# A change to a kernel

A Trainium2 kernel in raw Bass. Each change is traced through the code before it is run; then its result is given, and at the end why.

## The inputs

From the reference program:

~~~python
D_MODEL = 1024
BATCH = 1
SEQ = 512
DEPTH = 2
CHUNK = 64
MIX_WIDTH = D_MODEL
ATT_HEADS = 8
ATT_HEAD_DIM = 64
ATT_WIDTH = ATT_HEADS * ATT_HEAD_DIM
LEFT_CHUNKS = 8
BAND = (LEFT_CHUNKS + 1) * CHUNK
REL_CLIP = 256
RET_HEADS = 4
RET_HEAD_DIM = 128
RET_WIDTH = RET_HEADS * RET_HEAD_DIM
SPLIT_WIDTHS = (ATT_WIDTH, ATT_WIDTH, ATT_WIDTH, ATT_WIDTH,
                RET_WIDTH, RET_WIDTH, RET_WIDTH, RET_WIDTH)
IN_WIDTH = sum(SPLIT_WIDTHS)
EPS = 1e-6
ROPE_BASE = 10000.0
NEG_INF = -1e30
DEPTH_2 = 1
D_MIX = D_MODEL
N_MIXERS = 4
GROUP_W = D_MIX // N_MIXERS
HEAD_DIM = 64
N_HEADS_GROUP = GROUP_W // HEAD_DIM
QK_SCALE = HEAD_DIM ** -0.5
POOL_WINDOWS = (2, 4, 8, 16)
POOL_CH = GROUP_W // len(POOL_WINDOWS)
MAX_WINDOW = 16
RWKV_DECAY_LORA = 64
RWKV_A_LORA = 64
RWKV_GATE_LORA = 128
RWKV_COLS = 3 * GROUP_W + RWKV_DECAY_LORA + RWKV_A_LORA + RWKV_GATE_LORA
RWKV_GN_EPS = 64e-5
GLA_GATE_LORA = 16
GLA_GATE_TAU = 16.0
GLA_COLS = 4 * GROUP_W + GLA_GATE_LORA
def setup_inputs(seed=0):
    out = dict(first_inputs(seed))
    for name, value in second_inputs(seed + 1).items():
        if name != "x":
            out[name + "_2"] = value
    return out
def setup_inputs(seed=0):
    import zlib
    import numpy as np
    out = dict(_drawn_inputs(seed))
    spreads = {}
    factors = {'rel_bias': 6.771,
     'pool_b_2': 8.0,
     'rwkv_w2_2': 2.879,
     'rwkv_k_k_2': 15.825,
     'rwkv_ln_w_2': 2.683,
     'rwkv_ln_b_2': 29.314}
    for name, (base, spread) in spreads.items():
        noise = np.random.default_rng([zlib.crc32(name.encode()), seed]).standard_normal(out[name].shape)
        drawn = base * np.exp(spread * noise) if base else spread * noise
        out[name] = __import__('jax').numpy.asarray(drawn.astype(out[name].dtype))
    for name, factor in factors.items():
        out[name] = (out[name] * factor).astype(out[name].dtype)
    return out
~~~

## The kernel

This version passes the check below. Parts that the changes do not touch are left out, as marked.

~~~python
import itertools
import math
from contextlib import ExitStack
import concourse.bass as bass
import numpy as np
from concourse import mybir
F32 = mybir.dt.float32
F32R = mybir.dt.float32r
I32 = mybir.dt.int32
ALU = mybir.AluOpType
ACT = mybir.ActivationFunctionType
AX_X = mybir.AxisListType.X
P = 128
# ... lines 14 to 16 left out
TT = SEQ // P
CHUNK = 64
# ... lines 19 to 26 left out
G = 256
# ... lines 28 to 32 left out
ORDER = (32, 16, 8, 4, 2, 1, 64, 128, 256)
HALF_E = math.exp(-0.5)
# ... lines 35 to 38 left out
FFN_NORM, MIX_NORM, LAST_NORM = (2, 4), 3, 6
# ... lines 40 to 43 left out
TIME_BEFORE = {1: 0, 2: 1, MIX_NORM: 2, 4: MIX_NORM, LAST_NORM: 4}
ATT_STEPS = [(j, q) for j in range(ATT_HEADS // 2) for q in range(TT)]
# ... lines 46 to 59 left out
MIXER = {"same_head": (0, 128), "before": (128, 64), "upto": (192, 64), "pairs": (256, 7 * 128),
         "pairs_ts": (1152, 64), "restart": (1216, 512), "chunk_pairs": (1728, 6 * 64), "chunk_ident": (2112, 64)}
N_MIXER = 2176
SHARED_BY = {}
for _sem, _names in (
# ... lines 65 to 71 stand in the diff
        ("inverse by S", "Pm,Gv,W1")):
    SHARED_BY.update((_name, _sem) for _name in _names.split(","))
class Signals:
    def __init__(self, nc, ctx, known):
        self.nc, self.ctx, self.known = nc, ctx, known
        self.sems, self.count, self.at, self.bank = {}, {}, {}, {}
    def sem(self, name):
        if self.known is None:
            name = "counting"
        if name not in self.sems:
            self.sems[name] = self.ctx.enter_context(self.nc.semaphore(name.replace(" ", "_")))
# ... lines 83 to 86 left out
    def of(self, name, *key):
        if self.known is None:
            return self.sem(name), 1
        name, value = self.known[(name, *key)]
        return self.sem(name), value
class Engine:
    def __init__(self, e, signals):
        self.e, self.signals, self.last, self.seen = e, signals, None, {}
    def up(self, name, *key, by=1):
        s, sem = self.signals, SHARED_BY.get(name, name)
        s.count[sem] = s.count.get(sem, 0) + by
        s.at[(name, *key)] = self.last = (sem, s.count[sem])
        return s.sem(sem), by
    def mark(self, name, *key):
        if self.last:
            self.signals.at[(name, *key)] = self.last
    def before(self):
        return self.signals.sem(self.last[0]), self.last[1]
    def wait_ge(self, sem, value):
        if value > self.seen.get(sem.name, 0):
            self.seen[sem.name] = value
            self.e.wait_ge(sem, value)
# ... lines 109 to 133 left out
        self.nc, self.names, self.at, self.end = nc, names, -(-at // 32) * 32, end
    def room(self, name, *shape, dt=F32):
        self.names[name] = self.names.get(name, 0) + 1
        size = -(-int(np.prod(shape)) * 4 // 32) * 32
# ... lines 138 to 142 left out
class Memory:
# ... lines 144 to 155 left out
        self.ones = stay.room("ones", P)
# ... lines 157 to 160 left out
        self.small = stay.room("small", 256)
# ... lines 162 to 166 left out
        self.squares = {}
# ... lines 168 to 171 left out
        self.banks = [ctx.enter_context(nc.psum_tensor(f"bank{i}", [P, 512], F32)) for i in range(BANKS)]
# ... lines 173 to 175 left out
        for norm, at in ((FFN_NORM[0], self.gates_at), (FFN_NORM[1], self.scores_at)):
# ... lines 177 to 198 left out
        m.inverse = r.room("inverse", SEQ)
# ... lines 200 to 214 left out
    def mixers(self, region, rotary_at, xg_at, phase_at, end):
# ... lines 216 to 219 left out
        m.lora = r.room("lora", 2, G)
        m.gla_w2 = r.room("gla_w2", G)
        m.pool_w = r.room("pool_w", 2, 64)
# ... lines 223 to 228 stand in the diff
            kq, c2 = r.room(f"kq_{name}", 2, 2, SEQ), r.room(f"c_{name}", 2, SEQ)
            k2, q2 = kq[:, 0], kq[:, 1]
            m.operands[name] = (q2, k2, c2, r.room(f"v_{name}", TT, 512))
            if name == "hgrn":
# ... lines 233 to 236 left out
        m.near = r.room("near", 4, TT * P)
# ... lines 238 to 245 left out
        m.mixed = r.room("mixed", 8, SEQ)
        m.shifted = r.room("shifted", 2, SEQ)
        r = region(xg_at, phase_at)
        m.kkE, m.rE, m.bI, m.kI = (r.room(n, 2, SEQ) for n in ("kkE", "rE", "bI", "kI"))
# ... lines 250 to 252 left out
        m.sigma, m.cum, m.a_gate, m.tmp = (r.room(n, 2, SEQ) for n in ("sigma", "cum", "a_gate", "tmp"))
        m.eB = region(rotary_at, xg_at).room("eB", 2, SEQ)
# ... lines 255 to 258 left out
        m.M_rk, m.M_rb = (r.room(n, 4, TT * P)[:, :, 0:TT * CHUNK] for n in ("M_rk", "M_rb"))
        m.W2T = r.room("W2T", TT, 2, P)
        y_at = r.at
        m.Pm, m.A_ak = (r.room(n, k, TT * P)[:, :, 0:TT * CHUNK] for n, k in (("Pm", 4), ("A_ak", 2)))
        m.Gv = r.room("Gv", 4, TT * 64)
        r = region(factors_at, kept_at)
        m.X, m.XT, m.AT = (r.room(n, 4, TT * P)[:, :, 0:TT * CHUNK] for n in ("X", "XT", "AT"))
# ... lines 266 to 276 left out
        at, n = COLS[name]
        return self.cols[:, at:at + n]
    def col(self, name, i, rows=slice(0, P)):
        if name == GAINS[MID_NORM]:
            return self.mid_gain[:, i:i + 1]
        at = COLS[name][0] + i
        return self.cols[rows, at:at + 1]
    def table(self, name):
        at, n = MIXER[name]
        return self.mix.mixer[:, at:at + n]
# ... lines 287 to 297 left out
def flat(ap):
    return ap.rearrange("p a b -> p (a b)")
def tiles(ap):
    return ap.rearrange("p (a b) -> p a b", b=P)
def chunks(ap):
    return ap.rearrange("p (a b) -> p a b", b=CHUNK)
# ... lines 304 to 309 left out
def over_tiles(ap, n=TT):
    return ap.unsqueeze(1).to_broadcast([P, n, ap.shape[-1]])
def halves(ap, m, right, dims="p (n c) -> p n c"):
    v = ap.rearrange(dims, c=2 * m) if "t" not in dims else ap.rearrange(dims, t=TT, c=2 * m)
    at = slice(m, 2 * m) if right else slice(0, m)
# ... lines 315 to 324 left out
def blk(i):
    return slice(i * P, (i + 1) * P)
def heads(ap):
    return ap.rearrange("p (h d) -> p h d", d=64)
# ... lines 329 to 336 left out
def tensor_engine(e, s, mem, units):
    p, of, bank = Engine(e, s), s.of, s.bank
    banks, x = mem.banks, mem.x
    emptied, held, turn, used = [None] * BANKS, set(), [0], [0]
    def take(key, freed_by):
        i = turn[0] % BANKS
        while i in held:
            turn[0] += 1
            i = turn[0] % BANKS
        turn[0] += 1
        if emptied[i]:
            p.wait_ge(*of(*emptied[i]))
        bank[key], emptied[i] = i, freed_by
        return i
# ... lines 351 to 356 left out
    def group(out, pairs, *signal):
        for n, (lhsT, rhs) in enumerate(pairs):
            made = e.matmul(out, lhsT, rhs, start=n == 0, stop=n == len(pairs) - 1)
        if signal:
            made.then_inc(*p.up(*signal))
    def transposes(i, blocks, *signal):
        for n, in_ in enumerate(blocks):
            made = e.transpose(banks[i][:, blk(n)], in_, mem.ident)
        made.then_inc(*p.up(*signal))
# ... lines 366 to 378 left out
        for _ in range(n_units):
# ... lines 380 to 457 left out
        for k, (made, squares) in enumerate(sums):
# ... lines 459 to 489 left out
    def layer(n):
# ... lines 491 to 501 left out
        for _ in token_major("rv", n, 1, n):
# ... lines 503 to 528 left out
        for _ in beside:
# ... lines 530 to 595 left out
        for _ in filling:
            pass
        out = {}
        for step, (g, half, pair) in enumerate(OUT_STEPS):
# ... lines 600 to 606 left out
            for f in two:
                for key in range(4):
                    c = blk((f % 2) * 4 + key)
                    p.wait_ge(*(of("ret low", n, TT - 1) if half else of("att low", n, key)))
# ... lines 611 to 629 left out
        for what, f in order[first:AHEAD]:
# ... lines 631 to 634 left out
        for what, f in order[AHEAD + 1:]:
# ... lines 636 to 639 left out
    def keep_busy(n):
        i = take(("unread", turn[0]), None)
        for _ in range(n):
            e.matmul(banks[i][:, :], mem.ones, mem.inv_rms, start=True, stop=True)
    def warm():
        i = take(("unread", turn[0]), None)
        p.wait_ge(*of("unread ones"))
        for _ in range(6):
            e.matmul(banks[i][:, :], mem.ones, mem.cos, start=True, stop=True)
    def mixers():
# ... lines 650 to 662 left out
        def linear_attention(name, fill):
            q2, k2, c2, v2 = m.operands[name]
            fill(0)
            p.wait_ge(*of("decay summed", name, 1))
            for two in HEAD_PAIRS:
                out = [take(("near", name, h), ("near", name, h)) for h in two]
                for t in range(TT):
                    for h, i in zip(two, out):
                        r, g = head_tile(h)
                        made = e.matmul(banks[i][:, blk(t)], k2[r, g, blk(t)], q2[r, g, blk(t)], start=True, stop=True)
                        if t == TT - 1:
                            made.then_inc(*p.up("near product", name, h))
            def scores(n):
                size, x2 = ORDER[n], m.E2[n % 2]
                p.wait_ge(*of("factors", name, n))
# ... lines 678 to 700 left out
                                    made.then_inc(*p.up("pairs", name, n, h))
                p.mark("factors read", name, n)
            for n in range(len(ORDER)):
# ... lines 704 to 714 stand in the diff
                p.wait_ge(*of("near done", name))
                p.wait_ge(*of("far", name, last - 1 + half, 3))
                p.wait_ge(*of(landed("v", 3), name, 3))
                for t in (2 * half, 2 * half + 1):
                    for h in HEADS:
                        v_cols = slice(h * 64, (h + 1) * 64)
                        products = [(m.near[:, near_slot(h), blk(t)], v2[:, t, v_cols])]
# ... lines 722 to 733 left out
        def gla_steps():
            projected("gla a", 0, "gla a landed")
            yield
            for f in range(2):
                i = take(("gla gate", f), ("gla sized", f))
                p.wait_ge(*of("gla a landed"))
# ... lines 740 to 753 left out
        linear_attention("hgrn", fill_hgrn)
        def rwkv_steps():
            for f in range(8):
# ... lines 757 to 763 stand in the diff
                    p.wait_ge(*of("rwkv tanh"))
                    group(banks[i][:, :], [(m.lora[r, 0, blk(f)], m.mixed[r, 6, :])], what + " in", f)
            i = take(("key norm",), ("key floored",))
            p.wait_ge(*of("key squares"))
# ... lines 768 to 774 stand in the diff
                p.wait_ge(*of("rwkv sigmoid"))
# ... lines 776 to 787 stand in the diff
            if n < 2:
                next(values_g)
                next(projections)
            elif n < 6:
# ... lines 792 to 798 left out
        linear_attention("gla", fill_gla)
        for _ in operand_prep:
            pass
        p.mark("TensorE at", "inverse")
        inverse(m)
# ... lines 804 to 813 stand in the diff
                        r, f = head_tile(h)
                        at = slice(P * t + CHUNK * c, P * t + CHUNK * c + CHUNK)
                        made = e.matmul(banks[i][rows_of(c), in_chunk(t)], left[r, f, at], right[r, f, at],
                                        start=True, stop=True)
                        if t == TT - 1 and c:
                            made.then_inc(*p.up(what + " product", h))
# ... lines 820 to 823 left out
                    made = e.matmul(out(banks[i], t, c), left(t, c), right(t, c), start=True, stop=True)
            made.then_inc(*p.up(*key))
        def chunk_of(ap):
# ... lines 827 to 836 stand in the diff
                      "bonus in")
        bonus = take(("bonus",), ("bonus",))
        held.add(bonus)
        for two in HEAD_PAIRS:
            gram("AT", two, m.bI, m.kkE)
# ... lines 842 to 851 left out
        def side_products():
            for two in HEAD_PAIRS:
                gram("A_ak", two, m.kI, m.kkE)
                yield
                for h in two:
                    v_cols = slice(G + h * 64, G + (h + 1) * 64)
                    p.wait_ge(*of("A_ak", h))
# ... lines 859 to 867 left out
        for size in (2, 4, 8, 16, 32):
            half_of = lambda ap, right, size=size: lambda t, c: halves(ap[rows_of(c), in_chunk(t)], size, right)
            compact = lambda b, t, c, size=size: b[rows_of(c), t * 32:(t + 1) * 32].rearrange("p (n c) -> p n c", c=size)
            def product(h):
                p.wait_ge(*of("below", size, h))
                p.wait_ge(*of("X made", size, h))
                per_chunk(("Pm product", size, h), ("Pm", size, h), chunk_of(m.CT[:, h % 2, :]),
                          chunk_of(m.X[:, h, :]), whole)
            def updates(h):
                p.wait_ge(*of("Pm", size, h))
                p.wait_ge(*of("XT made", size, h))
# ... lines 879 to 893 left out
        for _ in side:
            pass
        for two in HEAD_PAIRS:
            for h in two:
                p.wait_ge(*of("Gv", h))
                p.wait_ge(*of("XT made", 64, h))
# ... lines 900 to 978 left out
        for _ in filler:
# ... lines 980 to 1008 left out
def vector_engine(e, s, mem, units):
    v, of, x = Engine(e, s), s.of, mem.x
    done, used = [0], [0]
    def bank(*key):
        return mem.banks[s.bank[key]]
    def tt(out, a, b, op, *signal):
        v.wait_ge(*v.before())
        e.tensor_tensor(out, a, b, op).then_inc(*v.up(*signal))
    def ts(out, a, s1, s2, op0, op1, *signal):
        v.wait_ge(*v.before())
        e.tensor_scalar(out, a, s1, s2, op0, op1).then_inc(*v.up(*signal))
    def stt(out, a, scalar, b, op0, op1, *signal):
        v.wait_ge(*v.before())
        e.scalar_tensor_tensor(out=out, in0=a, scalar=scalar, in1=b, op0=op0, op1=op1).then_inc(*v.up(*signal))
# ... lines 1023 to 1028 left out
    def scan(out, data, *signal):
        v.wait_ge(*v.before())
        e.tensor_tensor_scan(out, mem.table("restart"), data, 0.0, ALU.mult, ALU.add).then_inc(*v.up(*signal))
# ... lines 1032 to 1035 left out
    STEP = ("VectorE step",)
# ... lines 1037 to 1050 left out
        for _ in range(n):
# ... lines 1052 to 1089 left out
        n, (inv_mid, squares, inv_ffn) = MID_NORM, (mem.mid_roots[:, k, :] for k in range(3))
# ... lines 1091 to 1129 left out
    def layer(n):
        m, small = mem.layers[n], mem.small
# ... lines 1132 to 1171 left out
        for _ in product("rv", 1):
# ... lines 1173 to 1189 left out
        for _ in beside:
# ... lines 1191 to 1216 left out
        def scores(j, q):
            keys = (q + 1) * P
            if not (j or q):
                v.wait_ge(*of("ret values", n, RET_HEADS - 1))
            for k in range(2):
# ... lines 1222 to 1224 left out
                if 4 * j + q >= 2:
                    before = ATT_STEPS[4 * j + q - 2]
# ... lines 1227 to 1252 left out
        for _ in filling:
# ... lines 1254 to 1269 left out
        for step, (g, half, pair) in enumerate(OUT_STEPS):
# ... lines 1271 to 1313 left out
    def mixers():
        m, n, small = mem.mix, MIX_NORM, mem.small
# ... lines 1316 to 1324 left out
        def linear_attention(name, fill, mix):
# ... lines 1326 to 1331 left out
            def logs(n):
# ... lines 1333 to 1341 left out
                if n >= 2:
                    v.wait_ge(*of("factors read", name, n - 2))
                elif name == "gla":
                    v.wait_ge(*of("factors read", "hgrn", len(ORDER) - 1 - n))
# ... lines 1346 to 1350 left out
            def factors(n):
                exps, k_and_q = by_halves(flat(m.E2[n % 2]), flat(k2), flat(q2), ORDER[n])
# ... lines 1353 to 1357 left out
            for h in HEADS:
                v.wait_ge(*of("near product", name, h))
                tt(tiles(m.near[:, near_slot(h), :]), tiles(bank("near", name, h)[:, :]), over_tiles(mem.ident), ALU.mult,
                   "near", name, h)
            def scores(n):
# ... lines 1363 to 1365 left out
                for k in range(2):
                    data = bank("pairs", name, n, k)[:, :].rearrange("p (t n c) -> p t n c", t=2 * TT, c=size)
                    near = flat(m.near[:, 2 * k:2 * k + 2, :]).rearrange("p (t n c) -> p t n c", t=2 * TT, c=2 * size)
                    v.wait_ge(*of("pairs", name, n, k))
                    v.wait_ge(*v.before())
                    e.copy_predicated(near[:, :, :, size:], mem.pair_mask(size, 2 * TT).bitcast(I32),
                                      data).then_inc(*v.up("pairs taken", name, n, k))
            for n in range(len(ORDER)):
                mix(n)
                if n + 1 < len(ORDER):
# ... lines 1376 to 1385 stand in the diff
                squares = groups_of(flat(k2 if name == "hgrn" else mem.square), G)
                v.wait_ge(*of("mixed landed", name, 1))
                tt(squares, y, y, ALU.mult, *STEP)
                width = G if name == "hgrn" else 64
                n_norms = TT * G // width
# ... lines 1391 to 1401 stand in the diff
                use()
                yield
        lb, e_lb, keep_lb = small[:, 160:162], small[:, 162:164], small[:, 164:166]
        logits = mem.cols[:, COLS["lb_logits"][0]:COLS["lb_logits"][0] + 2]
        tt(e_lb, logits, logits, ALU.subtract, "lb centred")
# ... lines 1407 to 1411 left out
        q2, k2, c2, _ = m.operands["hgrn"]
        low = m.E2[0]
        for f in range(2):
            use()
            v.wait_ge(*of("hgrn q", f))
            tt(q2[:, f, :], bank("hgrn q", f)[:, :], mem.inv_rms, ALU.mult, "hgrn q landed", f)
            use()
            v.wait_ge(*of("hgrn k", f))
            tt(k2[:, f, :], bank("hgrn k", f)[:, :], mem.inv_rms, ALU.mult, "hgrn k landed", f)
            v.wait_ge(*of("hgrn silu", f))
            v.wait_ge(*of("hgrn sigmoid", f))
# ... lines 1423 to 1427 left out
        v.wait_ge(*of("hgrn logs"))
        tt(c2, c2, low, ALU.add, *STEP)
        def gla_steps():
            q2, k2, c2, v2 = m.operands["gla"]
            use()
            v.wait_ge(*of("gla a", 0))
            tt(m.ga[0:16, :], bank("gla a", 0)[0:16, :], mem.inv_rms[0:16, :], ALU.mult, "gla a landed")
            yield
            for f in range(2):
                v.wait_ge(*of("gla gate", f))
                ts(c2[:, f, :], bank("gla gate", f)[:, :], mem.col("gla_b", f), 0.0, ALU.add, ALU.min, "gla low", f)
            for f in range(2):
                use()
                v.wait_ge(*of("gla q", f))
# ... lines 1442 to 1444 left out
                v.wait_ge(*of("gla k", f))
                tt(k2[:, f, :], bank("gla k", f)[:, :], mem.inv_rms, ALU.mult, "gla k landed", f)
                if f:
                    v.wait_ge(*of("gla logs"))
                    tt(flat(c2), flat(c2), flat(v2[:, 0:2, :]), ALU.subtract, *STEP)
                yield
        values_h, others, values_g = value_steps("hgrn"), gla_steps(), value_steps("gla")
# ... lines 1452 to 1457 left out
        finish_hgrn = linear_attention("hgrn", fill_hgrn, lambda n: None)
        mu = mem.cols[:, COLS["rwkv_mu"][0]:COLS["rwkv_mu"][0] + 8]
        ts(small[:, 100:108], mu, -1.0, 1.0, ALU.mult, ALU.add, "kept")
        def rwkv_steps():
            for f in range(8):
                shifted = m.shifted[:, f % 2, :]
                use()
                v.wait_ge(*of("rwkv", f))
                if f >= 2:
                    v.wait_ge(*of("rwkv own", f - 2))
                tt(shifted, bank("rwkv", f)[:, :], mem.inv_rms, ALU.mult, "rwkv landed", f)
                yield
                v.wait_ge(*of("rwkv own", f))
# ... lines 1471 to 1506 stand in the diff
            if n < 6:
# ... lines 1508 to 1514 stand in the diff
                    next(projections)
            else:
# ... lines 1517 to 1520 left out
        finish_gla = linear_attention("gla", fill_gla, mix_gla)
        for _ in operand_prep:
# ... lines 1523 to 1525 left out
    def inverse(m, finish_gla):
        fence("inverse")
        def masked(what, out, h, mask):
            v.wait_ge(*of(what + " product", h))
            tt(chunks(out), chunks(bank(what, h)[:, 0:TT * CHUNK]), over_tiles(mask), ALU.mult, what, h)
        def first_pairs(what, ap, h, mask, *signal):
            v.wait_ge(*of(what + " product", h))
# ... lines 1533 to 1545 stand in the diff
                    if h >= 2:
                        v.wait_ge(*of("Gv product", h - 2))
                    masked("A_ak", m.A_ak[:, h % 2, :], h, mem.table("before"))
# ... lines 1549 to 1558 left out
        for size in (2, 4, 8, 16, 32):
            def update(what, ap, right, h):
                part = halves(ap, size, right)
                v.wait_ge(*of(what + " step", size, h))
                tt(part, part, bank(what + " step", size, h)[:, 0:128].rearrange("p (n c) -> p n c", c=size),
                   ALU.add, what + " made", 2 * size, h)
            for h in HEADS:
                if h >= 2:
                    next(side, None)
# ... lines 1568 to 1573 stand in the diff
        for f in range(2):
            for c in (0, 1):
                v.wait_ge(*of("W2T product", f, c))
                ts(m.W2T[:, :, f, rows_of(c)], chunks(bank("W2T product", f, c)[:, 0:TT * CHUNK]), 1.0, None,
                   ALU.mult, ALU.bypass, "W2T", 2 * f + c)
    def recurrence(m):
        fence("recurrence")
        small, out_r = mem.small, m.y_tok["rwkv"]
# ... lines 1582 to 1602 left out
        def finish_tile(t):
            out, squares = out_r[:, t, :], m.U[:, t, :]
            mean, var = small[:, 128 + 8 * t:132 + 8 * t], small[:, 132 + 8 * t:136 + 8 * t]
            per_head = lambda ap: ap.unsqueeze(2).to_broadcast([P, 4, 64])
            v.wait_ge(*of("rwkv out landed", t))
# ... lines 1608 to 1613 left out
            v.wait_ge(*of("rwkv root", t))
# ... lines 1615 to 1621 left out
            rounded_low(m.y_low[part], tiles(bank("turned y", "rwkv", t)[:, 0:G]), m.y_high[part], "rwkv", t)
            yield
        filler, finishing = output_parts(), [finish_tile(i) for i in range(TT)]
        n_chunks = SEQ // CHUNK
        for c in range(n_chunks):
# ... lines 1627 to 1631 left out
            if c < n_chunks - 1:
# ... lines 1633 to 1635 left out
                v.wait_ge(*of("S read", c))
# ... lines 1637 to 1648 left out
        for _ in filler:
# ... lines 1650 to 1674 left out
def scalar_engine(e, s, mem, units, t):
    a, of, x = Engine(e, s), s.of, mem.x
    done, used = [0], [0]
    def bank(*key):
        return mem.banks[s.bank[key]]
    def act(out, in_, *signal, func=ACT.Identity, scale=1.0, bias=0.0, accum=None):
        if a.last:
            a.wait_ge(*a.before())
        e.activation(out, in_, func, bias=bias, scale=scale, accum_out=accum).then_inc(*a.up(*signal))
    STEP = ("ScalarE step",)
# ... lines 1685 to 1699 left out
        for _ in range(n):
# ... lines 1701 to 1714 left out
    def square(norm, f):
        before = TIME_BEFORE.get(norm)
# ... lines 1717 to 1742 left out
        n, (inv_mid, squares, inv_ffn) = MID_NORM, (mem.mid_roots[:, k, :] for k in range(3))
# ... lines 1744 to 1771 left out
    def layer(n):
        m, small = mem.layers[n], mem.small
# ... lines 1774 to 1781 left out
        def product(name, pieces):
            for u in range(KT // 2):
                use()
                for piece in range(pieces):
                    if u == KT // 2 - 1 and piece == pieces - 1:
                        for i in range(TT):
                            if landed(name, i) == name + " landed by S":
                                a.wait_ge(*of(name, n))
                                a.wait_ge(*of("rms side", n))
                                act(m.tok[name][:, i, :], bank(name, n, i)[:, :], landed(name, i), n, i,
                                    scale=mem.inv_rms_t[:, i:i + 1],
                                    func=ACT.Silu if name == "rg" else ACT.Identity)
                    yield
        for _ in product("rv", 1):
# ... lines 1796 to 1812 left out
        for _ in beside:
# ... lines 1814 to 1835 left out
        def turn_probs(j, q):
            keys = (q + 1) * P
# ... lines 1838 to 1872 left out
        for _ in filling:
            pass
        use()
        for j in range(4):
            a.wait_ge(*of("ag scaled", n, j))
# ... lines 1878 to 1883 left out
        for step, (g, half, pair) in enumerate(OUT_STEPS):
# ... lines 1885 to 1892 left out
    def feed_forward(w):
# ... lines 1894 to 1902 left out
        for f in range(FT):
            b = f % 2
            use(units_at(f))
            a.wait_ge(*of("gate scaled", w, f))
# ... lines 1907 to 1910 left out
    def mixers():
        m, n, small = mem.mix, MIX_NORM, mem.small
# ... lines 1913 to 1915 left out
        def linear_attention(name, fill):
            q2, k2, c2, v2 = m.operands[name]
            def factor(n):
# ... lines 1919 to 1921 left out
                scale = 1.0 if name == "hgrn" else 1.0 / 16
# ... lines 1923 to 1942 left out
            for n in range(len(ORDER)):
                if n + 1 < len(ORDER):
                    factor(n + 1)
                    fill(n + 1)
                elif name == "gla":
                    fill(n + 1)
                scores(n)
            if name == "hgrn":
# ... lines 1951 to 1958 stand in the diff
                a.wait_ge(*of("mean square", name))
                act(ms, ms, "root", name, func=ACT.Sqrt, scale=1.0 / width, bias=EPS)
            return finish
        def bend_gate(name):
            gate = m.operands[name][3][:, :, G:]
            a.wait_ge(*of(landed("v", TT - 1), name, TT - 1))
            act(gate, gate, "gate bent", name, func=ACT.Sigmoid if name == "hgrn" else ACT.Silu)
        def value_steps(name):
            for u in range(KT // 2):
                use()
                if u == KT // 2 - 1:
                    a.wait_ge(*of("v", name))
                    for i in range(TT):
                        act(m.operands[name][3][:, i, :], bank("v", name, i)[:, :], "v landed by S", name, i,
                            scale=mem.inv_rms_t[:, i:i + 1])
# ... lines 1974 to 1977 left out
        q2, k2, c2, _ = m.operands["hgrn"]
        low = m.E2[0]
        for f in range(2):
            use()
            a.wait_ge(*of("hgrn q landed", f))
            act(q2[:, f, :], q2[:, f, :], "hgrn silu", f, func=ACT.Silu)
            use()
            a.wait_ge(*of("hgrn k landed", f))
# ... lines 1986 to 1990 left out
        def gla_steps():
# ... lines 1992 to 1994 left out
            for f in range(2):
                a.wait_ge(*of("gla low", f))
# ... lines 1997 to 2009 left out
        values_h, others, values_g = value_steps("hgrn"), gla_steps(), value_steps("gla")
        def fill_hgrn(n):
            if n == 0:
# ... lines 2013 to 2015 left out
                for f in range(2):
                    for r in (slice(0, 64), slice(64, 128)):
                        a.wait_ge(*of("pool out", f, r.start))
                        act(m.y_pool[r, f, :], bank("pool out", f, r.start)[r, :], "y pool", f, r.start,
                            scale=mem.col("pool_scale", f, r), bias=small[r, 168 + f:169 + f])
            else:
                next(values_h if n < 3 else others if n < 8 else values_g)
        finish_hgrn = linear_attention("hgrn", fill_hgrn)
        def rwkv_steps():
            for f in range(8):
                use()
                a.wait_ge(*of("rwkv landed", f))
# ... lines 2028 to 2059 stand in the diff
            if n < 2:
                next(values_g)
                if n == 0:
# ... lines 2063 to 2084 stand in the diff
        fence("inverse")
        for i in range(TT):
            for name, out in (("tokA", m.tokA), ("tokB", m.tokB)):
                a.wait_ge(*of(name + " turned", i))
# ... lines 2089 to 2095 stand in the diff
                for h in two:
                    a.wait_ge(*of("Gv product", h))
                    a.wait_ge(*of("y made", "gla"))
# ... lines 2099 to 2103 left out
        for size in (2, 4, 8, 16, 32):
            def product(h):
                a.wait_ge(*of("Pm product", size, h))
                act(m.Pm[:, h, :], bank("Pm product", size, h)[:, 0:TT * CHUNK], "Pm", size, h)
            product(0)
            product(1)
            for h in HEADS:
# ... lines 2111 to 2116 stand in the diff
            pass
        for h in HEADS:
            a.wait_ge(*of("W1 product", h))
            act(m.W1[:, :, h * 64:(h + 1) * 64], groups_of(bank("W1 product", h)[:, 0:TT * 64], 64), "W1", h)
    def recurrence(m):
        fence("recurrence")
        small = mem.small
        for f in range(2):
            act(m.y_high[:, f, :], m.y_pool[:, f, :], "y high", "pool", f)
        for k, (name, f) in enumerate((name, f) for name in ("hgrn", "gla") for f in range(2)):
            a.wait_ge(*of("turned y", name, f))
            act(m.y_high[:, 2 + k, :], bank("turned y", name, f)[:, :], "y high", name, f,
                scale=mem.col(name + "_norm", f))
# ... lines 2130 to 2135 left out
        def tile_root(i):
            var = small[:, 132 + 8 * i:136 + 8 * i]
            a.wait_ge(*of("rwkv var", i))
            act(var, var, "rwkv root", i, func=ACT.Sqrt, scale=1.0 / 64, bias=GN_EPS)
        def tile_high(i):
            part = (slice(None), slice(6, 8), blk(i))
            a.wait_ge(*of("turned y", "rwkv", i))
            act(m.y_high[part], tiles(bank("turned y", "rwkv", i)[:, 0:G]), "y high", "rwkv", i)
        filler = output_parts()
        n_chunks = SEQ // CHUNK
        for c in range(n_chunks):
            if c < n_chunks - 1:
                if c >= 2:
                    a.wait_ge(*of("S", c - 1))
                for f in range(2):
                    act(m.fades[c % 2][:, f, :], mem.table("same_head"), "faded", c,
                        scale=m.eB[:, f, 64 * c + 63:64 * c + 64])
            next(filler)
            i = c // 2
            if c % 2 == 1:
                a.wait_ge(*of("rwkv out", i))
# ... lines 2157 to 2165 left out
        for _ in filler:
# ... lines 2167 to 2173 left out
    a.wait_ge(*of("ones"))
# ... lines 2175 to 2192 left out
def gpsimd_engine(e, s, mem, t):
    g, of = Engine(e, s), s.of
    STEP = ("GpSimdE step",)
    def tt(out, a, b, op, *signal):
        if g.last:
            g.wait_ge(*g.before())
        e.tensor_tensor(out, a, b, op).then_inc(*g.up(*signal))
# ... lines 2200 to 2204 left out
    def pool_squares(norm):
        for f in range(1, KT - (norm == LAST_NORM)):
            g.wait_ge(*of("square", norm, f))
            if norm == MID_NORM and f == 1:
                g.wait_ge(*of("squares weighed", 0))
            tt(mem.square_sum, mem.square_sum, mem.square_of(norm, f), ALU.add, "squares pooled", norm, f)
    def layer(n):
# ... lines 2212 to 2222 left out
        g.wait_ge(*of("rotated", n, "rk", 1))
# ... lines 2224 to 2263 left out
    def inverse(m):
# ... lines 2265 to 2271 left out
        def gate_steps():
            bonus = mem.small[:, 112:128]
# ... lines 2274 to 2287 left out
        for size in (2, 4, 8, 16, 32):
# ... lines 2289 to 2307 left out
    q, of, x = Engine(e, s), s.of, mem.x
# ... lines 2309 to 2330 left out
        mem, units = Memory(nc, ctx), unit_order(t)
# ... lines 2332 to 2352 left out
        at, n = MIXER[name]
        mixer[:, at:at + n] = a.reshape(a.shape[0], n)
    put("same_head", (r // 64 == c // 64).astype(f32))
    row, col = r % CHUNK, np.arange(CHUNK)[None, :]
# ... lines 2357 to 2428 left out
    _, known = program(None)
    nc, _ = program(known)
    got = run_bass_kernel_spmd(nc, [arrays], core_ids=[0]).results[0]["outT"]
    return got.transpose(2, 1, 0).reshape(1, SEQ, D)
~~~

## The check

Each version is built for the chip and then run in the instruction-level simulator with its race detector on. The run must end, and the outputs must be finite and agree with the reference within bounds. A version can fail by a data race, a semaphore race, a deadlock, NaN or inf, wrong values, a read of memory that it has not written, or a refusal by the build. The simulator fills memory that was never written with NaN and refuses most reads of bytes that still belong to an earlier tile.

## Change 1, to the kernel above

~~~diff
--- before.py
+++ after.py
@@ -65,7 +65,7 @@
         ("rwkv operands by T", "sigma in,a gate in,gate out,key norm,key turned,bonus in,tokA turned,tokB turned"),
         ("rwkv operands by S", "rwkv tanh,rwkv sigmoid,sigma,a gate,g tok,key squares,key spread,rwkv exps,rwkv fades,bonus,tokA,tokB,"
                                "rwkv own,X preset,XT preset"),
-        ("rwkv operands by V", "key floored,key scaled,sigma summed,sigma before,rE,rwkv landed,rwkv mixed"),
+        ("rwkv operands by V", "key floored,key scaled,sigma summed,bonus products,kkE,kI,rE,rwkv landed,rwkv mixed"),
         ("inverse by T", "AT product,X product,A_ak product,Gv product,M_rk product,M_rb product,W1 product,"
                          "W2T product,X step,XT step,Pm product"),
         ("inverse by V", "X made,AT,X,XT made,A_ak,M_rk,M_rb,W2T"),
@@ -223,6 +223,7 @@
         m.y_pool = r.room("y_pool", 2, SEQ)
         m.ga = r.room("ga", SEQ)
         m.y_tok = {name: r.room(f"y_{name}", TT, G) for name in ("hgrn", "rwkv", "gla")}
+        m.key_sq = flat(m.y_tok["rwkv"]).rearrange("p (f n) -> p f n", f=2)
         first_at = r.at
         m.operands = {}
         for name in ("hgrn", "gla"):
@@ -704,11 +705,11 @@
                 if n + 1 < len(ORDER):
                     fill(n + 1)
                 if name == "gla" and n == len(ORDER) - 1:
-                    keep_busy(3)
+                    fill(len(ORDER))
+                    keep_busy(2)
                 scores(n)
-            if name == "gla":
-                keep_busy(1)
-            fill(len(ORDER))
+            if name == "hgrn":
+                fill(len(ORDER))
             last = len(ORDER) - 1
             for half in range(2):
                 i = take(("mixed", name, half), ("mixed landed", name, half))
@@ -757,7 +758,6 @@
                 projected("rwkv", f, "rwkv landed", f)
                 yield
         def operand_steps():
-            yield
             for f in range(2):
                 for what, r in (("sigma", slice(0, 64)), ("a gate", slice(64, 128))):
                     i = take((what, f), (what, f))
@@ -768,7 +768,13 @@
             for t in range(TT):
                 for f in range(2):
                     at = 4 * t + 2 * f
-                    group(banks[i][:, at:at + 2], [(m.kI[:, f, blk(t)], mem.table("same_head")[:, 0:P:64])], "key norm")
+                    group(banks[i][:, at:at + 2], [(m.key_sq[:, f, blk(t)], mem.table("same_head")[:, 0:P:64])], "key norm")
+            yield
+            yield
+            for f in range(2):
+                i = take(("key turned", f), ("key scaled", f))
+                p.wait_ge(*of("key spread"))
+                transposes(i, [flat(m.key_sq)[:, blk(2 * t + f)] for t in range(TT)], "key turned", f)
             yield
             for half in range(2):
                 i = take(("gate out", half), ("g tok", half))
@@ -776,12 +782,6 @@
                 for j in range(2):
                     group(banks[i][:, j * G:(j + 1) * G], [(m.mixed[:, 7, blk(2 * half + j)], m.lora[:, 1, :])],
                           "gate out", half)
-            for f in range(2):
-                i = take(("key turned", f), ("key scaled", f))
-                p.wait_ge(*of("key spread"))
-                transposes(i, [flat(m.kI)[:, blk(2 * t + f)] for t in range(TT)], "key turned", f)
-            yield
-            yield
             yield
         projections, operand_prep = rwkv_steps(), operand_steps()
         def fill_gla(n):
@@ -804,10 +804,10 @@
         p.mark("TensorE at", "recurrence")
         recurrence(m)
     def inverse(m):
-        before_products = ("rE",)
+        operand_of = {"AT": "kkE", "X": "kkE", "A_ak": "kI", "M_rk": "rE", "M_rb": "rE"}
         def gram(what, two, left, right):
             out = [take((what, h), {"AT": ("XT made", 2, h), "X": ("X made", 2, h)}.get(what, (what, h))) for h in two]
-            p.wait_ge(*of(*before_products))
+            p.wait_ge(*of(operand_of[what]))
             for t in range(TT):
                 for c in (0, 1):
                     for h, i in zip(two, out):
@@ -827,10 +827,12 @@
             return lambda t, c: ap[rows_of(c), in_chunk(t)]
         whole = lambda b, t, c: b[rows_of(c), in_chunk(t)]
         def turn_operands(t):
+            p.wait_ge(*of("kI"))
             for name, pair in (("tokA", (m.kkE, m.kI)), ("tokB", (m.bI, m.mixed[:, 4:6, :]))):
                 i = take((name, t), (name, t))
                 transposes(i, [pair[n // 2][:, n % 2, blk(t)] for n in range(4)], name + " turned", t)
         def bonus_sums(t):
+            p.wait_ge(*of("bonus products"))
             for f in range(2):
                 at = 4 * t + 2 * f
                 group(banks[bonus][:, at:at + 2], [(m.sigma[:, f, blk(t)], mem.table("same_head")[:, 0:P:64])],
@@ -1376,10 +1378,11 @@
                     logs(n + 1)
                 if n:
                     scores(n - 1)
+                    if ORDER[n - 1] == 64:
+                        v.mark("near done", name)
                 if n + 1 < len(ORDER):
                     factors(n + 1)
                     fill(n + 1)
-            v.mark("near done", name)
             fill(len(ORDER))
             mix(len(ORDER))
             def finish():
@@ -1391,11 +1394,13 @@
                 ms = small[:, 128:128 + n_norms]
                 split = lambda ap: ap.rearrange("p t (h d) -> p (t h) d", d=width)
                 reduce(ms, split(squares), "mean square", name)
+                yield
                 v.wait_ge(*of("root", name))
                 recip(ms, ms, *STEP)
                 tt(split(y), split(y), ms.unsqueeze(2).to_broadcast([P, n_norms, width]), ALU.mult, *STEP)
                 v.wait_ge(*of("gate bent", name))
                 tt(y, y, v2[:, :, G:], ALU.mult, "y made", name)
+                yield
             return finish
         def value_steps(name):
             for u in range(KT // 2):
@@ -1471,36 +1476,35 @@
                 stt(m.mixed[:, f, 1:], shifted[:, 0:SEQ - 1], mem.col("rwkv_mu", f), m.mixed[:, f, 1:],
                     ALU.mult, ALU.add, "rwkv mixed", f)
                 yield
-        rr, rk, kk, eI = m.mixed[:, 0:2, :], m.mixed[:, 2:4, :], m.bI, m.rE
+        rr, rk, kk, eI = m.mixed[:, 0:2, :], m.mixed[:, 2:4, :], m.kI, m.rE
         def operand_steps():
-            yield
             norms = small[:, 176:192]
             v.wait_ge(*of("key norm"))
             ts(norms, bank("key norm")[:, 0:16], 1e-24, None, ALU.max, ALU.bypass, "key floored")
             yield
-            v.wait_ge(*of("sigma", 1))
-            for f in range(2):
-                scan(m.cum[:, f, :], m.sigma[:, f, :], "sigma summed", f)
-            tt(m.tmp, m.cum, m.sigma, ALU.subtract, "sigma before")
             for f in range(2):
                 v.wait_ge(*of("key turned", f))
                 stt(kk[:, f, :], rk[:, f, :], mem.col("rwkv_k_k", f), bank("key turned", f)[:, :], ALU.mult, ALU.mult,
                     "key scaled", f)
             yield
+            for f in range(2):
+                v.wait_ge(*of("sigma", f))
+                scan(m.cum[:, f, :], m.sigma[:, f, :], "sigma summed", f)
+            yield
             v.wait_ge(*of("a gate", 1))
-            v.wait_ge(*of("rwkv exps"))
-            tt(m.kkE, kk, m.tmp, ALU.mult, *STEP)
             tt(m.bI, kk, m.a_gate, ALU.mult, *STEP)
-            stt(m.bI, m.bI, -1.0, eI, ALU.mult, ALU.mult, *STEP)
-            yield
             for f in range(2):
                 ts(m.tmp[:, f, :], m.a_gate[:, f, :], 1.0, mem.col("rwkv_k_a", f), ALU.subtract, ALU.mult, *STEP)
                 stt(rk[:, f, :], m.tmp[:, f, :], 1.0, rk[:, f, :], ALU.add, ALU.mult, *STEP)
-                stt(m.sigma[:, f, :], rr[:, f, :], mem.col("rwkv_r_k", f), rk[:, f, :], ALU.mult, ALU.mult, *STEP)
-            yield
-            tt(m.kI, rk, eI, ALU.mult, *STEP)
+                stt(m.sigma[:, f, :], rr[:, f, :], mem.col("rwkv_r_k", f), rk[:, f, :], ALU.mult, ALU.mult,
+                    "bonus products")
             v.wait_ge(*of("rwkv fades"))
-            tt(m.rE, rr, m.eB, ALU.mult, "rE")
+            stt(m.bI, m.bI, -1.0, eI, ALU.mult, ALU.mult, *STEP)
+            by_chunk = lambda ap: flat(ap).rearrange("p (n c) -> p n c", c=CHUNK)
+            out, keys, fades = by_chunk(m.kkE), by_chunk(kk), by_chunk(m.eB)
+            ts(out[:, :, 0:1], keys[:, :, 0:1], 1.0, None, ALU.mult, ALU.bypass, *STEP)
+            tt(out[:, :, 1:], keys[:, :, 1:], fades[:, :, 0:CHUNK - 1], ALU.mult, "kkE")
+            tt(m.kI, rk, eI, ALU.mult, "kI")
             yield
         projections, operand_prep = rwkv_steps(), operand_steps()
         def fill_gla(n):
@@ -1508,7 +1512,8 @@
                 if n < 2:
                     next(values_g)
                 if n == 0:
-                    finish_hgrn()
+                    for _ in finish_hgrn():
+                        pass
                 next(projections)
                 if n in (2, 4):
                     next(projections)
@@ -1533,13 +1538,15 @@
             v.wait_ge(*v.before())
             e.copy_predicated(chunks(ap), over_tiles(mask).bitcast(I32),
                               chunks(bank(what, h)[:, 0:TT * CHUNK])).then_inc(*v.up(*signal))
-        v.wait_ge(*of("X preset"))
-        v.wait_ge(*of("XT preset"))
         for h in HEADS:
             masked("AT", m.AT[:, h, :], h, mem.table("before"))
+            v.wait_ge(*of("XT preset", h))
             first_pairs("AT", m.XT[:, h, :], h, mem.chunk_pairs(1), "XT made", 2, h)
+            v.wait_ge(*of("X preset", h))
             first_pairs("X", m.X[:, h, :], h, mem.table("pairs_ts"), "X made", 2, h)
-        finish_gla()
+        tt(m.rE, m.mixed[:, 0:2, :], m.eB, ALU.mult, "rE")
+        finishing = finish_gla()
+        next(finishing)
         def side_products():
             for two in HEAD_PAIRS:
                 for h in two:
@@ -1568,6 +1575,8 @@
                 if size < 32:
                     update("X", m.X[:, h, :], False, h)
                 update("XT", m.XT[:, h, :], True, h)
+            if size == 2:
+                next(finishing)
             next(side, None)
         for _ in side:
             pass
@@ -1951,8 +1960,13 @@
                 fill(len(ORDER))
             for half in range(2):
                 a.wait_ge(*of("mixed", name, half))
+                if name == "gla" and half:
+                    preset("XT", m.XT)
                 act(m.y_tok[name][:, 2 * half:2 * half + 2, :], groups_of(bank("mixed", name, half)[:, :], G),
                     "mixed landed", name, half, scale=0.125 if name == "hgrn" else 1.0)
+                if name == "gla" and not half:
+                    a.wait_ge(*of("factors read", "gla", len(ORDER) - 1))
+                    preset("X", m.X)
             def finish():
                 width = G if name == "hgrn" else 64
                 ms = small[:, 128:128 + TT * G // width]
@@ -2028,32 +2042,34 @@
                 a.wait_ge(*of("kept"))
                 act(m.mixed[:, f, :], m.shifted[:, f % 2, :], "rwkv own", f, scale=small[:, 100 + f:101 + f])
                 yield
+        def key_squares():
+            a.wait_ge(*of("rwkv mixed", 3))
+            for f in range(2):
+                act(m.key_sq[:, f, :], m.mixed[:, 2 + f, :], "key squares", func=ACT.Square, scale=mem.col("rwkv_k_k", f))
+        def low_rank_tanh():
+            a.wait_ge(*of("rwkv mixed", 6))
+            act(m.mixed[0:64, 6, :], m.mixed[0:64, 6, :], "rwkv tanh", func=ACT.Tanh)
         def operand_steps():
+            yield
+            a.wait_ge(*of("key inverse"))
+            act(heads(flat(m.key_sq)), small[:, 176:192].unsqueeze(2).to_broadcast([P, 16, 64]), "key spread")
             a.wait_ge(*of("rwkv mixed", 7))
-            act(m.mixed[0:64, 6, :], m.mixed[0:64, 6, :], "rwkv tanh", func=ACT.Tanh)
             a.wait_ge(*of("xg read", MIX_NORM))
-            for f in range(2):
-                act(m.kI[:, f, :], m.mixed[:, 2 + f, :], "key squares", func=ACT.Square, scale=mem.col("rwkv_k_k", f))
-            yield
             for f in range(2):
                 for what, out, bias in (("sigma", m.sigma, "rwkv_w0"), ("a gate", m.a_gate, "rwkv_a0")):
                     a.wait_ge(*of(what + " in", f))
                     act(out[:, f, :], bank(what, f)[:, :], what, f, func=ACT.Sigmoid, bias=mem.col(bias, f))
             act(m.mixed[:, 7, :], m.mixed[:, 7, :], "rwkv sigmoid", func=ACT.Sigmoid)
-            a.wait_ge(*of("key norm"))
-            a.wait_ge(*of("key inverse"))
-            act(heads(flat(m.kI)), small[:, 176:192].unsqueeze(2).to_broadcast([P, 16, 64]), "key spread")
-            yield
+            act(small[:, 250:251], mem.ones[:, 0:1], *STEP, func=ACT.Exp)
+            yield
+            yield
+            a.wait_ge(*of("sigma summed", 1))
+            act(m.rE, m.cum, "rwkv exps", func=ACT.Exp, scale=HALF_E)
+            act(m.eB, m.cum, "rwkv fades", func=ACT.Exp, scale=-HALF_E)
             for half in range(2):
                 a.wait_ge(*of("gate out", half))
                 act(m.g_tok[:, 2 * half:2 * half + 2, :], groups_of(bank("gate out", half)[:, :], G),
                     "g tok", half)
-            yield
-            a.wait_ge(*of("sigma before"))
-            act(m.tmp, m.tmp, *STEP, func=ACT.Exp, scale=-HALF_E)
-            act(m.rE, m.cum, "rwkv exps", func=ACT.Exp, scale=HALF_E)
-            act(m.eB, m.cum, "rwkv fades", func=ACT.Exp, scale=-HALF_E)
-            yield
             yield
         projections, operand_prep = rwkv_steps(), operand_steps()
         def fill_gla(n):
@@ -2063,22 +2079,23 @@
                     finish_hgrn()
                 next(projections)
             elif n < 6:
+                if n == 2:
+                    bend_gate("gla")
                 next(projections)
                 if n in (2, 4):
                     next(projections)
+                if n == 3:
+                    key_squares()
+                elif n == 4:
+                    low_rank_tanh()
             else:
                 next(operand_prep)
-            if n == 4:
-                bend_gate("gla")
-        def preset(name, out, behind):
-            a.wait_ge(*(of(behind, "gla", len(ORDER) - 1) if name == "X" else of(behind, "gla", 1)))
+        def preset(name, out):
             for h in HEADS:
-                act(chunks(out[:, h, :]), over_tiles(mem.table("chunk_ident")), name + " preset")
+                act(chunks(out[:, h, :]), over_tiles(mem.table("chunk_ident")), name + " preset", h)
         finish_gla = linear_attention("gla", fill_gla)
         for _ in operand_prep:
             pass
-        preset("X", m.X, "factors read")
-        preset("XT", m.XT, "mixed")
         inverse(m, finish_gla)
         recurrence(m)
     def inverse(m, finish_gla):
@@ -2089,7 +2106,6 @@
                 act(out[:, i, :], bank(name, i)[:, :], name, i)
         a.wait_ge(*of("bonus in"))
         act(mem.small[:, 112:128], bank("bonus")[:, 0:16], "bonus")
-        finish_gla()
         def side_products():
             for two in HEAD_PAIRS:
                 yield
@@ -2111,6 +2127,8 @@
                 if h + 2 < 4:
                     product(h + 2)
                 else:
+                    if size == 2 and h == 2:
+                        finish_gla()
                     next(side, None)
             next(side, None)
         for _ in side:
~~~

### Trace

1. Hunks in order.
- `SHARED_BY`: `sigma before` goes; `bonus products,kkE,kI` join "rwkv operands by V".
- `Memory`: `m.key_sq`, a view of `m.y_tok["rwkv"]` as [P, 2, 512].
- TensorE: `fill(9)` of gla goes before `scores(8)`; `keep_busy` changes; operand steps are reordered; gram waits become per operand; new waits on `kI` and `bonus products`.
- VectorE: earlier `near done`; `finish` becomes a generator; operand steps are rewritten; `rE` moves into `inverse`; presets are waited per head; `finish_gla` is split.
- ScalarE: presets move into gla's mixed loop; `key_squares` and `low_rank_tanh` go to fills 3 and 4; the gate is bent at fill 2; `finish_gla` moves to size 2, h 2.

2. `key_sq`: `y_tok` is `room(..., TT, G)`, 4·256 = 1024 floats; `flat` then `(f n)`, f=2, gives 2×512. Norm column `4*t + 2*f` plus head j spreads to flat column (2t+f)·128 + 64j, which is `blk(2 * t + f)`. The printed users of `y_rwkv` are in the recurrence, far later. The layout holds and no space is added.

3. Who writes `key_sq` before each read? ScalarE's `key_squares` writes at fill 3; TensorE waits `key squares`. The chain `key norm`, `key floored`, `key inverse` comes before `key spread` overwrites it, and TensorE waits `key spread` before transposing. The producer of `key inverse` is left out. The dropped wait on `key norm` is covered if that producer follows `key floored`, which writes the `small[:, 176:192]` that the spread reads.

4. Can ScalarE block at fills 3 and 4? VectorE lands f at fills: 0; 1; 2 and 3 at fill 2; 4 at fill 3; 5 and 6 at fill 4; 7 at fill 5. The second half of each pair is presumably taken in `mix` (its body is left out). Then `rwkv mixed` 3 comes in mix(2) and 6 in mix(4), before VectorE asks for the next logs. ScalarE gives `rwkv own` 3 in fill 2, and `own` 5 and 6 in fill 4 before `low_rank_tanh()`. TensorE's fill 4 supplies both projections without waiting for ScalarE's later work. No circle appears.

5. Operand steps by fill (6, 7, 8, 9).
- TensorE: sigma in, a gate in and key norm; nothing; key turned; gate out.
- VectorE: floored; key scaled; scans; the rest.
- ScalarE: nothing; spread, sigma, gate and sigmoid; nothing; exps, fades and g tok.

VectorE's fill 7 waits `key turned` of TensorE's fill 8. Is that a deadlock? TensorE first runs scores(6), whose factors VectorE made in iteration 5. `key turned` needs `key spread` from ScalarE's fill 7, which needs VectorE's fill 6. It resolves.

6. Banks, counting takes from fill 6: 1-4 sigma and gate, 5 key norm, 6-7 pairs 5, 8-9 pairs 6, 10-11 key turned. With eight banks, take 9 waits `sigma` 0, and takes 10 and 11 wait `a gate` 0 and `sigma` 1. All come from ScalarE's fill 7, before its scores(6). If far takes four, gate out (16, 17) waits pairs 6, taken by VectorE in iteration 7. Fill 9: ScalarE waits `sigma summed` (VectorE fill 8) and `gate out`, now ahead of scores(8); VectorE then waits `rwkv fades`. This closes.

7. `near done`: at n=7, `ORDER[6]` is 64, so the mark follows scores(6), the last size that `copy_predicated` takes; 128 and 256 go through `far`, for which TensorE waits separately. The mark is not early.

8. `kI` lies where `xg` was. ScalarE's spread precedes its `xg read` wait, and VectorE now writes `kk = m.kI`. Could that overwrite `xg` under a read? `key turned` is issued after every rwkv projection on TensorE, and the Trainium skill's TensorE page states that matmuls complete in program order. VectorE waits `key turned`, so the readers are done. Sigma and the exps still follow the `xg read` wait.

9. Values. The scan restarts at each chunk, so exp(-HALF_E·(cum−sigma)) at a token is `eB` at the token before, and 1 at a chunk's first. `out[:, :, 0:1]` copies keys, and `out[:, :, 1:]` multiplies by `fades[:, :, 0:CHUNK - 1]`: the same quantity. `bI` is kk·gate, then times −eI after `rwkv fades`, which follows `rwkv exps`. `kkE` reads kk before `tt(m.kI, rk, eI)` replaces it. All operands are SBUF fp32 of matching shapes ([P,16,63]). `key_squares` reads rk before VectorE alters it, since `a gate` 1 is later in ScalarE's waited chain.

10. `m.rE` still holds eI until VectorE's `tt(m.rE, ...)` in `inverse`, after `kI` and `bI` on the same engine with a completion wait each. Gram M_rk and M_rb wait `rE`; AT and X wait `kkE`, which follows `bI`; A_ak and the transposes wait `kI`. `bonus products` resolves to the second increment, f=1. Every name is produced.

11. Presets. X still waits `factors read` 8 and XT still waits `mixed` gla 1. VectorE now writes `AT` of head 0 before any preset wait; is the old memory still read? `AT product` comes after the mixed matmuls on TensorE, in completion order too, so those reads are over. Each `copy_predicated` waits its own head's preset.

12. `y made` of gla now follows VectorE's size-2 updates, while A_ak is masked at h=2, before it. Does A_ak cover the gate that `finish` reads? If lines 233-236 and 255-258 add no offset, operands run kq 8 KiB, c 4, v 8 per mixer, so v_gla is at 32-40 KiB. M_rk 8, M_rb 8, W2T 4, Pm 8 and A_ak 4 reach exactly 32, and Gv begins there. That agrees with ScalarE's guard of Gv by `y made`. A_ak then lies on c_gla, already dead. The region's start is left out, so this is a fit, not a proof.

13. Does ScalarE's wait for `y made` block size 2? Its side's first `next` meets a `yield` at h=2; Gv comes at h=3, after all four products. `finish_gla()` at h=2 needs `mean square`, made before the loop. VectorE's updates need only TensorE steps. Gv banks start no earlier than V's h=2 mask, leaving at most four step banks for size 2, too few to wrap onto Gv. TensorE's interleaving lines are left out; nothing printed closes a cycle.

14. `bend_gate("gla")` at fill 2: `values_g` has had hgrn fills 8 and 9 and gla fills 0 and 1, four steps, so the values are landed. `small[:, 250:251]` is inside 256 columns; no printed line uses it.

15. No fault stands on the printed lines. The riskiest access is A_ak's write ahead of `y made`, closed by the layout in which Gv, not A_ak, meets v_gla; the next is VectorE's write of `kI`, closed by `key turned`. The remaining risk lies in the unprinted regions and GpSimdE order. The forecast is a pass.

Verdict before the run: it passes the check (chance of passing: 77 in 100).

### Result

The version passed the check. It also gave the right result on a Trainium2 chip.

## Why change 1 passed

A near version deadlocked:

~~~text
DeadlockException: Deadlock detected!
simulate(): machine quiescent with 5 timeline(s) still parked — deadlock:
  Core 0: DVE waits for ACT, ACT waits for DVE.
  Core 0: DVE is stuck at I-11419 (EventSemaphore, just before kernel.py:1027): root (Sem232) is 1 and must be >= 2. ACT I-14532 (Activation, kernel.py:1692) would add 1, but comes 4 instructions after I-14528, where ACT is stuck.
  Core 0: ACT is stuck at I-14528 (EventSemaphore, just before kernel.py:1692): y_made (Sem175) is 1 and must be >= 2. DVE I-11425 (TensorTensor, kernel.py:1018) would add 1, but comes 4 instructions after I-11419, where DVE is stuck.
[cut]
~~~

From that version to this one:

~~~diff
--- before.py
+++ after.py
@@ -2128,7 +2128,7 @@
                     product(h + 2)
                 else:
+                    if size == 2 and h == 2:
+                        finish_gla()
                     next(side, None)
-            if size == 2:
-                finish_gla()
             next(side, None)
         for _ in side:
~~~

The near version broke in the size-2 pass in `inverse`. ScalarE's `side_products` waits for `y made` of gla before it writes Gv, and VectorE makes `y made` only in the second part of `finish`, after `v.wait_ge(*of("root", name))`. That root is ScalarE's own `act(ms, ms, "root", name, func=ACT.Sqrt, ...)`, inside `finish_gla()`. The root must therefore come earlier in ScalarE's program than the `y made` wait.

Here `if size == 2 and h == 2: finish_gla()` stands before that trip's `next(side, None)`, which only reaches the first `yield`. The Gv wait comes at h = 3. The root itself needs `mean square`, which VectorE issues in `next(finishing)` before the size loop, so nothing closes a circle.

The near version called `finish_gla()` after the whole h loop. The h = 3 trip then reached the `y made` wait first. The message names this pair: DVE stuck on root, 1 of 2; ACT stuck on `y_made`, 1 of 2; ACT's I-14532, which would raise root, 4 instructions after I-14528. The first count of each is hgrn's. The rule, that a wait must not precede on its own queue the instruction its signal depends on, follows from the code and the message. The chip result was also right.

The trace in hindsight. Step 13 decided it: it placed the first `yield` at h = 2, Gv "at h=3, after all four products", and `finish_gla()` at h = 2 with `mean square` already issued. It left the link through `root` to `y made` implicit, and step 15 ranked A_ak and `kI` as riskier.

Steps 3, 4, 6, 12 and 13 rested partly on left-out lines: the producer of `key inverse`, the body of `mix`, the far takes, the region offsets, and TensorE's interleaving. The pass settles that no deadlock or reported race came from them in this run; the exact layout guessed in step 12 remains unprinted.

To carry over. When a finishing step is split across two engines and moved into an interleaved loop, step each generator to its yield and check that every signal the other engine needs is issued before this engine's own wait on that engine's reply.
